# A change to a kernel

A Trainium2 kernel in Tile for eight cores. Each change is traced through the code before it is run; then its result is given, and at the end why.

## The inputs

From the reference program:

~~~python
D_MODEL = 1024
BATCH = 1
SEQ = 256
DEPTH = 2
CHUNK = 64
Q_BLOCK = 128
EPS = 1e-6
ROPE_BASE = 10000.0
RET_HEADS = 4
RET_DK = 128
RET_DV = 256
RET_QK = RET_HEADS * RET_DK
RET_V = RET_HEADS * RET_DV
LRU_WIDTH = D_MODEL
LRU_BLOCKS = 8
LRU_BW = LRU_WIDTH // LRU_BLOCKS
CONV_W = 4
LRU_C = 8.0
FOX_HEADS = 8
FOX_DH = 128
FOX_W = FOX_HEADS * FOX_DH
D_FF = 4 * D_MODEL
N_BRANCH = 3
SPLITS = (RET_QK, RET_QK, RET_V, RET_V, LRU_WIDTH, LRU_WIDTH, FOX_W, FOX_W, FOX_W, FOX_HEADS, N_BRANCH * D_MODEL)
D_IN = 2 * RET_QK + 2 * RET_V + 2 * LRU_WIDTH + 3 * FOX_W + FOX_HEADS + N_BRANCH * D_MODEL
kernel_name = 'chunk_causal_hybrid_retention_rglru_fox_block'
_drawn_inputs = setup_float32
def setup_float32(seed: int = 0) -> dict:
    key = jax.random.key(0)
    ks = jax.random.split(key, 28)
    f32 = jnp.float32
    L, D = DEPTH, D_MODEL
    def nrm(k, shape, scale):
        return jax.random.normal(k, shape, f32) * scale
    a0 = jax.random.uniform(ks[14], (L, LRU_WIDTH), f32, 0.9, 0.999)
    s = a0 ** (1.0 / LRU_C)
    lam = jnp.log(s) - jnp.log1p(-s)
    return {
        'x': nrm(ks[0], (BATCH, SEQ, D), 1.0),
        'c': nrm(ks[1], (BATCH, D), 1.0),
        'ada_w': nrm(ks[2], (L, D, 6 * D), D ** -0.5),
        'ada_b': nrm(ks[3], (L, 6 * D), 0.02),
        'norm_pre_mix': 1.0 + nrm(ks[4], (L, D), 0.05),
        'norm_post_mix': 1.0 + nrm(ks[5], (L, D), 0.05),
        'norm_pre_mlp': 1.0 + nrm(ks[6], (L, D), 0.05),
        'norm_post_mlp': 1.0 + nrm(ks[7], (L, D), 0.05),
        'w_in': nrm(ks[8], (L, D, D_IN), D ** -0.5),
        'conv_w': nrm(ks[9], (L, CONV_W, LRU_WIDTH), CONV_W ** -0.5),
        'conv_b': nrm(ks[10], (L, LRU_WIDTH), 0.02),
        'lru_w_a': nrm(ks[11], (L, LRU_BLOCKS, LRU_BW, LRU_BW), LRU_BW ** -0.5),
        'lru_b_a': nrm(ks[12], (L, LRU_WIDTH), 0.02),
        'lru_w_x': nrm(ks[13], (L, LRU_BLOCKS, LRU_BW, LRU_BW), LRU_BW ** -0.5),
        'lru_b_x': nrm(ks[15], (L, LRU_WIDTH), 0.02),
        'lru_lambda': lam,
        'fox_b_f': jax.random.uniform(ks[16], (L, FOX_HEADS), f32, 1.0, 5.0),
        'ret_w_o': nrm(ks[17], (L, RET_V, D), RET_V ** -0.5),
        'lru_w_o': nrm(ks[18], (L, LRU_WIDTH, D), LRU_WIDTH ** -0.5),
        'fox_w_o': nrm(ks[19], (L, FOX_W, D), FOX_W ** -0.5),
        'w_out': nrm(ks[20], (L, D, D), D ** -0.5),
        'mlp_w1': nrm(ks[21], (L, D, D_FF), D ** -0.5),
        'mlp_w2': nrm(ks[22], (L, D_FF, D), D_FF ** -0.5),
    }
def setup_float32(seed=0):
    import zlib
    import numpy as np
    out = dict(_drawn_inputs(seed))
    spreads = {}
    factors = {'conv_b': 3.109, 'lru_b_a': 34.473, 'lru_b_x': 8.0}
    for name, (base, spread) in spreads.items():
        noise = np.random.default_rng([zlib.crc32(name.encode()), seed]).standard_normal(out[name].shape)
        drawn = base * np.exp(spread * noise) if base else spread * noise
        out[name] = jnp.asarray(drawn.astype(out[name].dtype))
    for name, factor in factors.items():
        out[name] = (out[name] * factor).astype(out[name].dtype)
    return out
def setup_inputs():
    return {k: jnp.asarray(v).astype(jnp.bfloat16) for k, v in setup_float32(0).items()}
~~~

## The kernel

This version passes the check below.

~~~python
import numpy as np
from concourse import mybir
import concourse.bass as bass
BF = mybir.dt.bfloat16
F32 = mybir.dt.float32
AF = mybir.ActivationFunctionType
ALU = mybir.AluOpType
AX = mybir.AxisListType
S, D, L, NCORE = 256, 1024, 2, 8
EPS = 1e-6
CLAMP = 40.0
GC = 2.0 * 0.7978845608028654
def input_shard_spec():
    return {}
def _bf16(a):
    import ml_dtypes
    return np.ascontiguousarray(a.astype(ml_dtypes.bfloat16))
def _consts():
    p = np.arange(128)
    ident = np.eye(128)
    rot = np.zeros((128, 128))
    for d in range(64):
        rot[d, d + 64] = -1.0
        rot[d + 64, d] = 1.0
    inv = (10000.0 ** (-np.arange(64, dtype=np.float32) / 64)).astype(np.float32)
    ang = np.arange(S, dtype=np.float32)[None, :] * inv[:, None]
    cos = np.concatenate([np.cos(ang)] * 2, axis=0)
    sin = np.concatenate([np.sin(ang)] * 2, axis=0)
    same = (p[:, None] // 8 == p[None, :] // 8).astype(np.float64)
    cb = np.concatenate([ident, rot.T, cos, sin, same / D], axis=1)
    t = np.arange(S)
    dec = np.zeros((8, 128, 386))
    for c in range(8):
        lg = np.log(1.0 - 2.0 ** (-5.0 - c // 2))
        dt = np.abs(t[:, None] - t[None, :])
        ok = (t[:, None] // 64) <= (t[None, :] // 64)
        m = np.where(ok, np.exp(dt * lg), 0.0) * 128 ** -0.5
        dec[c, :, :256] = m[:128]
        dec[c, :, 256:384] = m[128:, 128:]
        dec[c, :, 384 + c % 2] = 1.0
    return _bf16(cb), _bf16(dec.reshape(1024, 386))
def kernel(tc, ins, outs):
    nc = tc.nc
    cbn, decn = _consts()
    cb_d = nc.inline_tensor(cbn, name="c_bf")
    dec_d = nc.inline_tensor(decn, name="c_dec")
    sync, act, dve, pool_e, pe = nc.sync, nc.scalar, nc.vector, nc.gpsimd, nc.tensor
    groups = [list(range(NCORE))]
    with tc.sbuf_pool(name="sb", bufs=1) as sb, tc.psum_pool(name="ps", bufs=1) as pp:
        def T(shape, dt, name, tag=None, bufs=1):
            return sb.tile(shape, dt, name=name, tag=tag or name, bufs=bufs)
        def tmp(name, dt=F32, n=256):
            return T([128, n], dt, name, tag=f"tmp{n}{'f' if dt == F32 else 'b'}", bufs=9 if n == 256 else 8)
        def col(name, n=1):
            return T([128, n], F32, name, tag=f"col{n}", bufs=16)
        def big():
            return pp.tile([128, 512], F32, name="big", tag="big", bufs=4)
        def sm():
            return pp.tile([128, 512], F32, name="sm", tag="sm", bufs=2)
        zt = T([128, 512], BF, "zt")
        dve.memset(zt[:], 0.0)
        last = [None]
        def mm(*a, **k):
            last[0] = pe.matmul(*a, **k)
            return last[0]
        def spin(n, after=True):
            d = pp.tile([128, 512], F32, name="spin", tag="spin", bufs=1)
            if after:
                with tc.issue_after(last[0].ins):
                    for _ in range(n):
                        pe.matmul(d[:], zt[:, 0:128], zt[:], start=True, stop=True)
            else:
                for _ in range(n):
                    pe.matmul(d[:], zt[:, 0:128], zt[:], start=True, stop=True)
        def smb():
            return pp.tile([128, 1024], BF, name="smb", tag="sm", bufs=2)
        cb = T([128, 896], BF, "cb")
        xn_in = [T([128, D], BF, f"xin{t}") for t in range(2)]
        for t in range(2):
            act.dma_start(out=xn_in[t][:], in_=ins["x"][0][t * 128:(t + 1) * 128, :])
        sync.dma_start(out=cb[:, 0:128], in_=cb_d[:, 0:128])
        rowA = T([96, 128], BF, "rowA")
        pool_e.dma_start(out=rowA[:], in_=ins["ada_b"].rearrange("l (r p) -> (l r) p", p=128))
        rowB = T([80, 128], BF, "rowB")
        for i, nm in enumerate(("norm_pre_mix", "norm_post_mix", "norm_pre_mlp", "norm_post_mlp")):
            pool_e.dma_start(out=rowB[16 * i:16 * i + 16, :], in_=ins[nm].rearrange("l (r p) -> (l r) p", p=128))
        act.preload_act_table_set("natural_log_exp_and_others")
        pid = nc.sync.partition_id()
        pida = nc.gpsimd.partition_id()
        cf = T([128, 256], F32, "cf")
        selj = T([128, 8, 128], BF, "selj")
        dec = T([128, 386], BF, "dec")
        tom = T([128, 384], BF, "tom")
        ident, rotT, cos, sin = cb[:, 0:128], cb[:, 128:256], cb[:, 256:512], cb[:, 512:768]
        tri, ones, mask = (tom[:, i * 128:(i + 1) * 128] for i in range(3))
        triones = tom[:, 0:256]
        grp, identf = cf[:, 0:128], cf[:, 128:256]
        idpar = T([128, 2, 128], BF, "idpar")
        modrx = [T([128, 8, n], F32, f"modrx{i}") for i, n in enumerate((16, 16, 16, 16, 32))]
        hT = {i: [T([128, 128, 8], BF, f"hT{i}{t}") for t in range(2)] for i in (1, 2, 3)}
        yT = [[T([128, 8, 256], BF, f"yT{l}{b}") for b in range(3)] for l in range(L)]
        rx = [[T([128, D], BF, f"rx{i}{t}") for t in range(2)] for i in range(4)]
        fin = [T([128, 8, 128], BF, f"fin{t}") for t in range(2)]
        flat = lambda ls: [a for b in ls for a in b]
        shared = [t[:] for t in modrx + flat(hT.values()) + flat(yT) + flat(rx) + fin]
        hist = []
        def load(out, in_):
            i = sync.dma_start(out=out, in_=in_)
            if len(hist) >= 4:
                tc.add_manual_dep(i.ins, hist[-4].ins.name,
                                  mybir.DependencyInfo(mybir.DependencyClass.Sync, mybir.DependencyReason.DATA),
                                  reason="load depth")
            hist.append(i)
        c128 = pid * 128
        W, ada = {}, {}
        smr = T([16, 128], BF, "smr")
        bf = T([128, L], BF, "bf")
        xb = [T([128, 128], BF, f"xb{t}") for t in range(2)]
        pend = {}
        def later(g, fn):
            pend.setdefault(g, []).append(fn)
        def release(g, after=None):
            n0 = len(hist)
            for fn in pend.pop(g, ()):
                fn()
            if after is not None and len(hist) > n0:
                tc.add_manual_dep(hist[n0].ins, after.ins.name,
                                  mybir.DependencyInfo(mybir.DependencyClass.Sync, mybir.DependencyReason.DATA),
                                  reason="load group")
        def load_ada(l, ch):
            a = T([128, 2048], BF, f"ada{l}{ch}", tag="ada", bufs=3)
            for q in range(2):
                load(a[:, q * 1024:(q + 1) * 1024],
                     ins["ada_w"][l][bass.ds(pid * 128, 128), ch * 2048 + q * 1024:ch * 2048 + (q + 1) * 1024])
            ada[l, ch] = a
        small = sync.dma_start
        cT = T([128, 1], BF, "cT")
        small(out=cT[:], in_=ins["c"].rearrange("b (p o) -> (b p) o", o=1)[bass.ds(pid * 128, 128), :])
        load_ada(0, 0)
        def load_cols(l, nm, src, off, n=128):
            w = T([128, 8, n], BF, f"w{nm}{l}", tag=f"w{nm}")
            v = src.rearrange("(k p) n -> p k n", p=128)
            for q in range(2):
                load(w[:, 4 * q:4 * q + 4, :], v[:, 4 * q:4 * q + 4, bass.ds(off, n)])
            W[l, nm] = w
        def load_smalls():
            ad = pool_e.dma_start
            ad(out=smr[0:8, :], in_=ins["conv_w"].rearrange("l w c -> (l w) c")[:, bass.ds(pida * 128, 128)])
            for i, nm in enumerate(["conv_b", "lru_b_a", "lru_b_x", "lru_lambda"]):
                ad(out=smr[8 + 2 * i:10 + 2 * i, :], in_=ins[nm][:, bass.ds(pida * 128, 128)])
            for q in range(L):
                ad(out=bf[:, q:q + 1], in_=ins["fox_b_f"][q][bass.ds(pida, 1)].partition_broadcast(128))
        def load_consts():
            load(cb[:, 128:896], cb_d[:, 128:896])
            load(dec[:], dec_d[:][bass.ds(pid * 128, 128), :])
        def load_xb():
            for t in range(2):
                small(out=xb[t][:], in_=ins["x"][0].rearrange("s (j f) -> (s j) f", j=8)[bass.ds(pid * 128 + t * 1024, 128), :])
        win_off = {"lx": 3072, "fq": 5120, "fk": 6144, "ly": 4096, "rg": 2048, "g0": 8200, "g1": 9224, "g2": 10248}
        wo_nm = {"o0": "ret_w_o", "o1": "lru_w_o", "o2": "fox_w_o"}
        def load_one(l, nm):
            win = ins["w_in"][l]
            wv = win.rearrange("(k p) n -> p k n", p=128)
            if nm in win_off:
                load_cols(l, nm, win, pid * 128 + win_off[nm])
            elif nm in ("rq", "rk"):
                load_cols(l, nm, win, (pid // 2) * 128 + (512 if nm == "rk" else 0))
            elif nm in wo_nm:
                load_cols(l, nm, ins[wo_nm[nm]][l], pid * 128)
            elif nm == "a":
                wa = T([128, 2, 128], BF, f"wa{l}", tag="wa")
                for i, n_ in enumerate(["lru_w_a", "lru_w_x"]):
                    load(wa[:, i, :], ins[n_][l].rearrange("b i o -> (b i) o")[bass.ds(pid * 128, 128), :])
                W[l, "a"] = wa
            elif nm == "vf":
                W[l, "v"] = wvt = T([128, 8, 386], BF, f"wv{l}", tag="wv")
                load(wvt[:, :, 384:385], wv[:, :, bass.ds(pid + 8192, 1)])
            elif nm == "v":
                wvt = W[l, "v"]
                for q in range(2):
                    load(wvt[:, 4 * q:4 * q + 4, 0:128], wv[:, 4 * q:4 * q + 4, bass.ds(pid * 128 + 7168, 128)])
                for q in range(2):
                    load(wvt[:, 4 * q:4 * q + 4, 128:384], wv[:, 4 * q:4 * q + 4, bass.ds((pid // 2) * 256 + 1024, 256)])
            elif nm == "out":
                wo = T([128, D], BF, f"wout{l}", tag="wout")
                load(wo[:], ins["w_out"][l][bass.ds(pid * 128, 128), :])
                W[l, "out"] = wo
            elif nm in ("1a", "1b"):
                if nm == "1a":
                    W[l, "1"] = T([128, 8, 512], BF, f"w1{l}", tag="w1")
                for q in ((0, 1) if nm == "1a" else (2, 3)):
                    load(W[l, "1"][:, 2 * q:2 * q + 2, :], ins["mlp_w1"][l].rearrange("(k p) n -> p k n", p=128)[:, 2 * q:2 * q + 2, bass.ds(pid * 512, 512)])
            elif nm == "2":
                w2 = T([128, 4, D], BF, f"w2{l}", tag="w2")
                for q in range(4):
                    load(w2[:, q, :], ins["mlp_w2"][l][bass.ds(pid * 512 + q * 128, 128), :])
                W[l, "2"] = w2
            else:
                load_ada(l, int(nm[-1]))
        def queue(g, l, nms):
            for nm in nms.split():
                later(g, lambda nm=nm: load_one(l, nm))
        queue("start", 0, "lx fq fk a vf v")
        later("start", load_consts)
        queue("start", 0, "rq rk rg ly g2 g0 ada1 g1 o2 o0 o1 out ada2")
        later("start", load_xb)
        queue("start", 0, "1a")
        queue("mix", 0, "1b 2")
        queue("up", 1, "ada0 lx fq fk")
        queue("down0", 1, "a vf")
        queue("down1", 1, "v rq")
        queue("h0", 1, "rk")
        queue("next", 1, "ly rg g2 g0 ada1 ada2 g1 o2 o0 o1 out")
        queue("mix1", 1, "1a 1b 2")
        release("start")
        epst = T([128, 1], F32, "epst")
        dve.memset(epst[:], EPS)
        c40 = T([128, 1], F32, "c40")
        dve.memset(c40[:], CLAMP)
        tiny = T([128, 1], F32, "tiny")
        dve.memset(tiny[:], 1e-18)
        def sigm(dst, z, n):
            act.activation(dst, z, AF.Exp, scale=-1.0)
            act.activation(dst, dst, AF.Ln, bias=1.0)
            act.activation(dst, dst, AF.Exp, scale=-1.0)
        E0 = mybir.EngineType
        order0 = tc.manual_schedule(engines={E0.PE, E0.Activation, E0.DVE})
        order0.__enter__()
        cz = col("cz")
        dve.tensor_scalar(cz[:], cT[:], -CLAMP, None, ALU.max)
        csg = col("csg")
        sigm(csg[:], cz[:], 1)
        cs = T([128, 1], BF, "cs")
        dve.tensor_tensor(cs[:], csg[:], cT[:], ALU.mult)
        adabT = T([128, L, 48], F32, "adabT")
        gT = T([128, 4, L, 8], F32, "gT")
        gidx = {1: 0, 2: 1, 4: 2, 5: 3}
        n_sems = 5 + 6 + 6 + 8 + 2
        with tc.collective(replica_groups=groups, shared_outs=shared, sems=n_sems) as cc:
            sem_i = [0]
            def xchg(dst, src, **kw):
                s = cc.sems[sem_i[0]]
                sem_i[0] += 1
                inc = cc.remote_dma_broadcast_einops(dst, src, remote_sem=s, **kw)
                cc.wait_inc(s, inc, acquire=[dst])
            def gather(dst, src):
                xchg(dst, src, repeat="R p f -> S p R f")
            mod, Mcol = {}, {}
            def mods_send(i, l, v0, nv):
                n = 8 * nv
                ps = sm()
                for m in range(n):
                    cc_ = (v0 * 8 + m) * 128
                    a = ada[l, cc_ // 2048]
                    mm(ps[:, m:m + 1], a[:, cc_ % 2048:cc_ % 2048 + 128], cs[:], start=True, stop=True)
                if i == 0:
                    spin(12)
                def fin_():
                    mp = T([128, n], F32, f"mp{i}")
                    dve.tensor_copy(mp[:], ps[:, :n])
                    gather(modrx[i][:], mp[:])
                return fin_
            def mods_recv(i, l, v0, nv):
                n = 8 * nv
                M = T([128, nv, 8], F32, f"M{i}")
                mt = T([128, n], F32, f"mt{i}")
                dve.tensor_reduce(mt[:], modrx[i][:].rearrange("p r f -> p f r"), axis=AX.X, op=ALU.add)
                dve.tensor_tensor(M[:].rearrange("p v j -> p (v j)"), mt[:], adabT[:, l, v0 * 8:v0 * 8 + n], ALU.add)
                for m in range(nv):
                    v = v0 + m
                    if v in (1, 4):
                        dve.scalar_tensor_tensor(M[:, m, :], M[:, m, :], 1.0, gT[:, gidx[v], l, :], ALU.add, ALU.mult)
                    elif v in (2, 5):
                        dve.tensor_tensor(M[:, m, :], M[:, m, :], gT[:, gidx[v], l, :], ALU.mult)
                    Mcol[l, v] = M[:, m, :]
            mexp = {}
            def mods_spread(l, vs):
                for v in vs:
                    e = mexp[l, v] = T([128, 16, 8], F32, "mexp", bufs=4)
                    dve.tensor_copy(e[:], Mcol[l, v].unsqueeze(1).to_broadcast([128, 16, 8]))
            def mods_expand(l, vs):
                p3 = sm()
                o = T([128, len(vs), 128], F32, f"mod{l}{vs[0]}")
                for i, v in enumerate(vs):
                    pe.transpose(p3[:, i * 128:(i + 1) * 128], mexp[l, v][:].rearrange("p i j -> p (i j)"), identf)
                    mod[l, v] = o[:, i, :]
                act.copy(o[:].rearrange("p v f -> p (v f)"), p3[:, 0:len(vs) * 128])
            spin(10, False)
            mods_out = mods_send(0, 0, 0, 2)
            ss = col("xss", 2)
            jk = T([128, D], BF, "xsq", tag="part", bufs=2)
            act.activation(jk[:], xn_in[0][:], AF.Square, accum_out=ss[:, 0:1])
            jk = T([128, D], BF, "xsq", tag="part", bufs=2)
            dve.scalar_tensor_tensor(jk[:], xn_in[1][:], 1.0, xn_in[1][:], ALU.mult, ALU.mult, accum_out=ss[:, 1:2])
            mods_out()
            xr = col("xr", 2)
            act.activation(xr[:], ss[:], AF.Ln, scale=1.0 / D, bias=epst[:])
            act.activation(xr[:], xr[:], AF.Exp, scale=-0.5)
            xnb = xn_in
            dve.tensor_scalar(xnb[0][:], xnb[0][:], xr[:, 0:1], None, ALU.mult)
            dve.tensor_scalar(xnb[1][:], xnb[1][:], xr[:, 1:2], None, ALU.mult)
            load_smalls()
            pool_e.memset(tom[:], 1.0)
            pool_e.memset(mask, 0.0)
            pool_e.affine_select(tri, tri, pattern=[[1, 128]], base=0, channel_multiplier=-1, compare_op=ALU.is_ge, fill=0.0)
            pool_e.affine_select(mask, mask, pattern=[[-1, 128]], base=0, channel_multiplier=1, compare_op=ALU.is_ge, fill=-1e30)
            pool_e.memset(selj[:], 0.0)
            for r in range(8):
                pool_e.affine_select(selj[:], selj[:], pattern=[[-1, 8], [1, 128]], base=128 * r, channel_multiplier=-8,
                                     compare_op=ALU.not_equal, fill=1.0)
            pAB = smb()
            pe.transpose(pAB[:, 0:96], rowA[:], ident[:96, :96])
            pe.transpose(pAB[:, 128:208], rowB[:], ident[:80, :80])
            dve.tensor_copy(adabT[:], pAB[:, 0:96].rearrange("p (l r) -> p l r", l=L))
            dve.tensor_copy(gT[:], pAB[:, 128:192].rearrange("p (g l r) -> p g l r", g=4, l=L))
            ptxs = []
            for t in range(2):
                for u in range(2):
                    ptx = big()[:, 0:256].bitcast(BF)
                    for j in range(4):
                        pe.transpose(ptx[:, j * 128:(j + 1) * 128], xnb[t][:, (4 * u + j) * 128:(4 * u + j + 1) * 128], ident)
                    ptxs.append(ptx)
            mods_recv(0, 0, 0, 2)
            h0 = []
            for t in range(2):
                hh = []
                for u in range(2):
                    h = T([128, 4, 128], BF, f"h0{t}{u}")
                    for j in range(4):
                        A, B = (Mcol[0, v][:, 4 * u + j:4 * u + j + 1] for v in (1, 0))
                        src = ptxs[2 * t + u][:, j * 128:(j + 1) * 128]
                        if u:
                            act.activation(h[:, j, :], src, AF.Identity, scale=A, bias=B)
                        else:
                            dve.tensor_scalar(h[:, j, :], src, A, B, ALU.mult, ALU.add)
                    hh.append(h)
                h0.append(hh)
            ptv = smb()
            pe.transpose(ptv[:, 0:16], smr[:], ident[:16, :16])
            vec = T([128, 16], F32, "vec")
            dve.tensor_copy(vec[:], ptv[:, 0:16])
            lam = vec[:, 14:16]
            lab = col("lab", 2)
            dve.scalar_tensor_tensor(lab[:], lam, -1.0, lam, ALU.mult, ALU.max)
            act.activation(lab[:], lab[:], AF.Exp, scale=-1.0)
            act.activation(lab[:], lab[:], AF.Ln, bias=1.0)
            lmn = col("lmn", 2)
            dve.tensor_scalar(lmn[:], lam, 0.0, None, ALU.min)
            sp = col("lsp", 2)
            dve.tensor_tensor(sp[:], lab[:], lmn[:], ALU.subtract)
            n8 = T([128, L], F32, "n8")
            dve.tensor_scalar(n8[:], sp[:], -8.0, None, ALU.mult)
            n16 = T([128, L], F32, "n16")
            dve.tensor_scalar(n16[:], sp[:], -16.0, None, ALU.mult)
            bff = T([128, L], F32, "bff")
            dve.tensor_copy(bff[:], bf[:])
            cdiag = T([128, 8, 128], BF, "cdiag")
            dve.tensor_copy(identf, ident)
            for i in range(8):
                dve.tensor_scalar(cdiag[:, i, :], ident, vec[:, i:i + 1], None, ALU.mult)
            order0.__exit__(None, None, None)
            x = [T([128, 128], F32, f"x0{t}") for t in range(2)]
            def load_x():
                for t in range(2):
                    dve.tensor_copy(x[t][:], xb[t][:])
            def rsqrt(src):
                lv = col("lv")
                act.activation(lv[:], src, AF.Ln, bias=epst[:])
                r = col("rr")
                act.activation(r[:], lv[:], AF.Exp, scale=-0.5)
                return r
            def sumsq(dst, src):
                jk = T([128, 128], BF, "sqj", bufs=2)
                act.activation(jk[:], src, AF.Square, accum_out=dst)
            def ms_init(xs):
                out = []
                for xt in xs:
                    ss = col("ss0")
                    sumsq(ss[:], xt[:])
                    p1 = sm()
                    pe.matmul(p1[:, 0:1], grp, ss[:], start=True, stop=True)
                    o = T([128, 1], F32, "ms0", bufs=2)
                    dve.tensor_scalar(o[:], p1[:, 0:1], EPS, None, ALU.add)
                    out.append(o)
                return out
            class Post:
                def __init__(self, rxs, G, xs, ms, nm, nxt=None):
                    self.rxs, self.G, self.xs, self.ms, self.nm, self.nxt = rxs, G, xs, ms, nm, nxt
                    self.p, self.m, self.st, self.p1, self.r1, self.r2, self.hb, self.a, self.sc = ([None, None] for _ in range(9))
                    self.xo, self.mso = [None, None], [None, None]
                def front(self, t, alloc):
                    p = self.p[t] = alloc()
                    for j in range(8):
                        pe.matmul(p[:, 0:128], selj[:, j, :], self.rxs[t][:, j * 128:(j + 1) * 128], start=j == 0, stop=j == 7)
                    s_ = self.st[t] = T([128, 3], F32, "st3", bufs=4)
                    m = self.m[t] = tmp("m", F32, 128)
                    dve.tensor_tensor(m[:], p[:, 0:128], self.G, ALU.mult)
                    sumsq(s_[:, 0:1], p[:, 0:128])
                    if self.nxt:
                        jk = tmp("xmj", BF, 128)
                        dve.scalar_tensor_tensor(jk[:], m[:], 2.0, self.xs[t][:], ALU.mult, ALU.mult, accum_out=s_[:, 1:2])
                        jk = tmp("mmj", BF, 128)
                        dve.scalar_tensor_tensor(jk[:], m[:], 1.0, m[:], ALU.mult, ALU.mult, accum_out=s_[:, 2:3])
                def mean(self, t):
                    n = 3 if self.nxt else 1
                    self.p1[t] = sm()
                    pe.matmul(self.p1[t][:, 0:n], grp, self.st[t][:, 0:n], start=True, stop=True)
                def c_r1(self, t, step=None):
                    if step != 1:
                        self.lv1 = col("lv")
                        act.activation(self.lv1[:], self.p1[t][:, 0:1], AF.Ln, bias=epst[:])
                        if step == 0:
                            return
                    self.r1[t] = col("rr")
                    act.activation(self.r1[t][:], self.lv1[:], AF.Exp, scale=-0.5)
                    if self.nxt:
                        sc = self.sc[t] = T([128, 1], F32, "sc2", bufs=4)
                        dve.tensor_copy(sc[:], self.p1[t][:, 1:2])
                    o = self.xo[t] = T([128, 128], F32 if self.nxt else BF, f"{self.nm}{t}")
                    dve.scalar_tensor_tensor(o[:], self.m[t][:], self.r1[t][:], self.xs[t][:], ALU.mult, ALU.add)
                    if not self.nxt:
                        gather(fin[t][:], o[:])
                def c_a(self, t):
                    a_ = self.a[t] = col("a_")
                    act.activation(a_[:], self.p1[t][:, 2:3], AF.Identity, scale=self.r1[t][:], bias=self.sc[t][:])
                def c_xa(self, t):
                    x_ = self.m[t] = tmp("xa", F32, 128)
                    dve.tensor_tensor(x_[:], self.xo[t][:], self.nxt[0], ALU.mult)
                def c_r2(self, t):
                    lv = col("lv2")
                    act.activation(lv[:], self.a[t][:], AF.Ln, scale=self.r1[t][:], bias=self.ms[t][:])
                    r = self.r2[t] = col("r2")
                    act.activation(r[:], lv[:], AF.Exp, scale=-0.5)
                def c_h(self, t):
                    h = self.hb[t] = tmp("hb", BF, 128)
                    dve.scalar_tensor_tensor(h[:], self.m[t][:], self.r2[t][:], self.nxt[1], ALU.mult, ALU.add)
                def c_ms(self, t):
                    b_ = self.mso[t] = T([128, 1], F32, f"ms{self.nm}{t}")
                    dve.tensor_scalar(b_[:], self.a[t][:], self.r1[t][:], self.ms[t][:], ALU.mult, ALU.add)
                def send(self, t):
                    p2 = smb()
                    pe.transpose(p2[:, 0:128], self.hb[t][:], ident)
                    hs = T([128, 128], BF, "hs", bufs=4)
                    done = act.copy(hs[:], p2[:, 0:128])
                    gather(self.nxt[2][t][:].rearrange("p (r i) j -> p r (i j)", r=8), hs[:])
                    return done
                def pair(self):
                    self.c_r1(0)
                    self.c_a(0)
                    self.c_r1(1, 0)
                    self.c_r2(0)
                    self.c_xa(0)
                    self.c_r1(1, 1)
                    self.c_h(0)
                    self.c_a(1)
                    self.c_xa(1)
                    self.c_r2(1)
                    self.send(0)
                    self.c_h(1)
                    done = self.send(1)
                    for t in range(2):
                        self.c_ms(t)
                    return done
            def a2a(part, dst):
                xchg(dst[:], part[:], rearrange="R (S i) f -> S (R i) f")
            def layer(l, x, ms, H, nat):
                w = lambda nm: W[l, nm]
                def tok(h, k):
                    return h[k // 4][:, k % 4, :] if nat else h[:, :, k]
                def proj(ps, nm, t, c0):
                    o = ps[:, c0 + t * 128:c0 + (t + 1) * 128]
                    for k in range(8):
                        pe.matmul(o, w(nm)[:, k, :], tok(H[t], k), start=k == 0, stop=k == 7)
                E = mybir.EngineType
                order = tc.manual_schedule(engines={E.PE, E.Activation, E.DVE})
                order.__enter__()
                both = lambda ps, nm, c0: [proj(ps, nm, t, c0) for t in range(2)]
                pL = pp.tile([128, 512], F32, name="pl", tag="pl", bufs=1)
                pA = big()
                for t in range(2):
                    proj(pL, "lx", t, 0)
                    proj(pA, "fq", t, 0)
                    proj(pA, "fk", t, 256)
                    if t == 0 and not nat:
                        spin(1, False)
                xp = T([128, 260], BF, "xp")
                dve.memset(xp[:, 0:3], 0.0)
                act.copy(xp[:, 3:259], pL[:, 0:256])
                kf = T([128, 256], BF, "kf")
                dve.tensor_copy(kf[:], pA[:, 256:512])
                qf = T([128, 256], BF, "qf")
                act.mul(qf[:], pA[:, 0:256], 128 ** -0.5)
                pU = sm()
                for i in range(4):
                    pe.matmul(pU[:, 0:256], cdiag[:, l * 4 + i, :], xp[:, i:i + 256], start=i == 0, stop=i == 3)
                ub = T([128, 256], BF, "ub")
                act.activation(ub[:], pU[:, 0:256], AF.Identity, bias=vec[:, 8 + l:9 + l])
                if l == 0:
                    par = col("par", 2)
                    dve.tensor_copy(par[:], dec[:, 384:386])
                    for a in range(2):
                        dve.tensor_scalar(idpar[:, a, :], ident, par[:, a:a + 1], None, ALU.mult)
                    dve.tensor_copy(grp, cb[:, 768:896])
                vf = T([128, 2, 128], BF, "vf")
                vr = T([128, 2, 256], BF, "vr")
                z = T([128, 2], F32, "z")
                zl = T([128, 512], F32, "zl", tag="z512")
                for t in range(2):
                    pv = big()
                    for k in range(8):
                        pe.matmul(pv[:, 0:385], tok(H[t], k), w("v")[:, k, 0:385], start=k == 0, stop=k == 7)
                    dve.tensor_scalar(z[:, t:t + 1], pv[:, 384:385], bff[:, l:l + 1], None, ALU.add)
                    if t == 0:
                        pZ = sm()
                        for i in range(2):
                            pe.matmul(pZ[:, 256 * i:256 * i + 256], w("a")[:, i, :], ub[:], start=True, stop=True)
                        act.copy(vf[:, t, :], pv[:, 0:128])
                        act.copy(vr[:, t, :], pv[:, 128:384])
                        for i in range(2):
                            dve.tensor_scalar(zl[:, 256 * i:256 * i + 256], pZ[:, 256 * i:256 * i + 256],
                                              vec[:, 10 + 2 * i + l:11 + 2 * i + l], -CLAMP, ALU.add, ALU.max)
                        el = T([128, 512], F32, "el")
                        act.activation(el[:], zl[:], AF.Exp, scale=-1.0)
                    pv1 = pv
                az = col("az", 2)
                dve.scalar_tensor_tensor(az[:], z[:], -1.0, z[:], ALU.mult, ALU.max)
                act.activation(az[:], az[:], AF.Exp, scale=-1.0)
                lz = col("lz", 2)
                act.activation(lz[:], az[:], AF.Ln, bias=1.0)
                mz = col("mz", 2)
                dve.tensor_scalar(mz[:], z[:], 0.0, None, ALU.min)
                act.activation(el[:], el[:], AF.Ln, bias=1.0)
                act.copy(vf[:, 1, :], pv1[:, 0:128])
                nlf = col("nlf", 2)
                dve.tensor_tensor(nlf[:], lz[:], mz[:], ALU.subtract)
                hi = T([128, 2], BF, "hi")
                nb = T([128, 2, 2, 128], BF, "nb")
                lo = col("lo", 2)
                dve.tensor_copy(hi[:], nlf[:])
                for t in range(2):
                    dve.tensor_scalar(nb[:, t, 0, :], ones, nlf[:, t:t + 1], None, ALU.mult)
                dve.tensor_tensor(lo[:], nlf[:], hi[:], ALU.subtract)
                for t in range(2):
                    dve.tensor_scalar(nb[:, t, 1, :], ones, lo[:, t:t + 1], None, ALU.mult)
                act.copy(vr[:, 1, :], pv1[:, 128:384])
                rr = tmp("r")
                act.activation(rr[:], el[:, 0:256], AF.Exp, scale=-1.0)
                pR = big()
                for t in range(2):
                    proj(pR, "rq", t, 0)
                    proj(pR, "rk", t, 256)
                P = T([128, 384], BF, "P")
                rs = col("rs", 2)
                ri = col("ri", 2)
                nm = col("nm", 2)
                sc_ = []
                for t in range(2):
                    n = 128 * (t + 1)
                    s_ = sm()
                    sc_.append(s_)
                    pe.matmul(s_[:, :n], qf[:, t * 128:(t + 1) * 128], kf[:, :n], start=True, stop=False)
                    pe.matmul(s_[:, n - 128:n], ident, mask, start=False, stop=False)
                    for e in range(2):
                        pe.matmul(s_[:, :n], nb[:, 0, e, :], triones[:, :n], start=False, stop=not t and e == 1)
                    if t:
                        for e in range(2):
                            pe.matmul(s_[:, 128:256], nb[:, 1, e, :], tri, start=False, stop=e == 1)
                qk = T([128, 512], BF, "qk")
                act.copy(qk[:], pR[:])
                pRo = big()
                pe.matmul(pRo[:], rotT, qk[:], start=True, stop=True)
                b2 = lambda a: a.unsqueeze(1).to_broadcast([128, 2, 256])
                r3 = lambda a: a.rearrange("p (a n) -> p a n", a=2)
                t1 = T([128, 2, 256], BF, "rt1")
                pool_e.tensor_tensor(t1[:], r3(qk[:]), b2(cos), ALU.mult)
                for t in range(2):
                    n = 128 * (t + 1)
                    dve.tensor_reduce(nm[:, t:t + 1], sc_[t][:, :n], axis=AX.X, op=ALU.max, negate=True)
                for t in range(2):
                    n, o0 = 128 * (t + 1), 128 * t
                    act.activation(P[:, o0:o0 + n], sc_[t][:, :n], AF.Exp, bias=nm[:, t:t + 1], accum_out=rs[:, t:t + 1])
                t2 = T([128, 2, 256], BF, "rt2")
                dve.tensor_tensor(t2[:], r3(pRo[:]), b2(sin), ALU.mult)
                for t in range(2):
                    n, o0 = 128 * (t + 1), 128 * t
                    dve.reciprocal(ri[:, t:t + 1], rs[:, t:t + 1])
                    dve.tensor_scalar(P[:, o0:o0 + n], P[:, o0:o0 + n], ri[:, t:t + 1], None, ALU.mult)
                qkr = T([128, 2, 256], BF, "qkr")
                dve.tensor_tensor(qkr[:], t1[:], t2[:], ALU.add)
                a2 = tmp("a2")
                act.activation(a2[:], rr[:], AF.Exp, scale=n16[:, l:l + 1])
                w1m = tmp("w1m")
                pool_e.tensor_scalar(w1m[:], a2[:], -1.0, 1.0, ALU.mult, ALU.add)
                av = tmp("av")
                act.activation(av[:], rr[:], AF.Exp, scale=n8[:, l:l + 1])
                ly = pL[:, 256:512]
                pG = big()
                pT = smb()
                both(pG, "rg", 0)
                for i in range(3):
                    pe.transpose(pT[:, i * 128:(i + 1) * 128], P[:, i * 128:(i + 1) * 128], ident)
                PT = T([128, 384], BF, "PT")
                act.copy(PT[:], pT[:, 0:384])
                lw = tmp("lw")
                act.activation(lw[:], w1m[:], AF.Ln, bias=tiny[:])
                pS0 = sm()
                pe.matmul(pS0[:, 0:256], qkr[:, 1, 0:128], qkr[:, 0, :], start=True, stop=True)
                pe.matmul(pS0[:, 256:384], qkr[:, 1, 128:256], qkr[:, 0, 128:256], start=True, stop=True)
                proj(pL, "ly", 0, 256)
                sT = T([128, 384], BF, "sT")
                dve.tensor_tensor(sT[:], pS0[:, 0:384], dec[:, 0:384], ALU.mult)
                pO = sm()
                pe.matmul(pO[:, 0:256], vf[:, 0, :], PT[:, 0:256], start=True, stop=False)
                pe.matmul(pO[:, 128:256], vf[:, 1, :], PT[:, 256:384], start=False, stop=True)
                yfox = T([128, 256], BF, "yfox")
                act.copy(yfox[:], pO[:, 0:256])
                gather(yT[l][2][:], yfox[:])
                cm = tmp("cm")
                dve.scalar_tensor_tensor(cm[:], lw[:], 0.5, el[:, 256:512], ALU.mult, ALU.subtract)
                sgr = tmp("sgr")
                act.activation(sgr[:], pG[:, 0:256], AF.Relu, bias=c40[:])
                gx = tmp("gx")
                act.activation(gx[:], cm[:], AF.Exp)
                uu = tmp("uu")
                pool_e.tensor_tensor(uu[:], gx[:], ub[:], ALU.mult)
                act.activation(sgr[:], sgr[:], AF.Exp, scale=-1.0, bias=c40[:])
                pRO = [big(), big()]
                mv = T([128, 2, 2], F32, "bmv", bufs=2)
                for t in range(2):
                    o = pRO[t][:, 0:256]
                    pe.matmul(o, sT[:, t * 128:(t + 1) * 128], vr[:, 0, :], start=True, stop=t == 0)
                    if t:
                        pe.matmul(o, sT[:, 256:384], vr[:, 1, :], start=False, stop=True)
                    st = T([128, 6], F32, "bst", bufs=2)
                    dve.bn_stats(st[:], o)
                    dve.bn_aggr(mv[:, t, :], st[:])
                proj(pL, "ly", 1, 256)
                both(pG, "g2", 256)
                pg = big()
                both(pg, "g0", 0)
                mods_out = mods_send(4, 1, 2, 4) if l else mods_send(1, 0, 2, 2)
                rlv = col("rlv", 2)
                act.activation(rlv[:], mv[:, :, 1], AF.Ln, bias=epst[:])
                act.activation(rlv[:], rlv[:], AF.Exp, scale=-0.5)
                y2 = tmp("y2")
                act.activation(y2[:], ly, AF.Square, scale=0.044715 ** 0.5)
                act.activation(sgr[:], sgr[:], AF.Ln, bias=1.0)
                g2 = T([128, 256], F32, "tg2")[:]
                act.activation(g2, pG[:, 256:512], AF.Relu, bias=c40[:])
                act.activation(sgr[:], sgr[:], AF.Exp, scale=-1.0)
                act.activation(g2, g2, AF.Exp, scale=-1.0, bias=c40[:])
                yn = T([128, 2, 256], BF, "yn")
                for t in range(2):
                    dve.tensor_scalar(yn[:, t, :], pRO[t][:, 0:256], mv[:, t, 0:1], rlv[:, t:t + 1],
                                      ALU.subtract, ALU.mult)
                yc = tmp("yc")
                dve.scalar_tensor_tensor(yc[:], y2[:], 1.0, ly, ALU.add, ALU.mult)
                zc = tmp("zc")
                dve.tensor_scalar(zc[:], yc[:], GC, -CLAMP, ALU.mult, ALU.max)
                sgl = tmp("sgl")
                act.activation(sgl[:], zc[:], AF.Exp, scale=-1.0)
                act.activation(g2, g2, AF.Ln, bias=1.0)
                act.activation(sgl[:], sgl[:], AF.Ln, bias=1.0)
                act.activation(g2, g2, AF.Exp, scale=-1.0)
                act.activation(sgl[:], sgl[:], AF.Exp, scale=-1.0)
                mods_out()
                pRT = sm()
                for t in range(2):
                    for a in range(2):
                        pe.matmul(pRT[:, t * 128:(t + 1) * 128], yn[:, t, a * 128:(a + 1) * 128], idpar[:, a, :],
                                  start=a == 0, stop=a == 1)
                srg = tmp("srg")
                dve.tensor_tensor(srg[:], sgr[:], pG[:, 0:256], ALU.mult)
                yret = T([128, 256], BF, "yret")
                dve.tensor_tensor(yret[:], pRT[:, 0:256], srg[:], ALU.mult)
                gather(yT[l][0][:], yret[:])
                both(pg, "g1", 256)
                hs = tmp("hscan")
                dve.tensor_tensor_scan(hs[:], av[:], uu[:], 0.0, ALU.mult, ALU.add)
                yh = tmp("yh")
                dve.tensor_tensor(yh[:], hs[:], ly, ALU.mult)
                ylru = T([128, 256], BF, "ylru")
                dve.tensor_tensor(ylru[:], sgl[:], yh[:], ALU.mult)
                gather(yT[l][1][:], ylru[:])
                t01 = T([128, 512], F32, "tg01")
                tg = {0: t01[:, 0:256], 1: t01[:, 256:512], 2: g2}
                dve.tensor_scalar(t01[:], pg[:], -CLAMP, None, ALU.max)
                sigm(t01[:], t01[:], 512)
                first = (2, 3, 4, 5) if l else (2, 3)
                mods_recv(4 if l else 1, l, 2, len(first))
                mods_spread(l, first)
                def partial(t, lhs_fn, rhs_fn, ks, nk, pt_, po):
                    for c, (lo_, hi_) in enumerate(((0, 512), (512, 768), (768, 1024))):
                        for k in ks:
                            pe.matmul(po[c][:, 0:hi_ - lo_], lhs_fn(k, t), rhs_fn(k, lo_, hi_), start=k == 0, stop=k == nk - 1)
                        if ks[-1] == nk - 1:
                            if c == 1:
                                dve.tensor_copy(pt_[:, lo_:hi_], po[c][:, 0:hi_ - lo_])
                            else:
                                done = act.copy(pt_[:, lo_:hi_], po[c][:, 0:hi_ - lo_])
                    return done if ks[-1] == nk - 1 else None
                def pbuf(nm, t):
                    return T([128, D], BF, f"{nm}{t}", tag="part", bufs=2)
                mg = [T([128, 128], BF, f"mg{t}") for t in range(2)]
                acc = [None, None]
                wo_ = lambda k, c0, c1: w("out")[:, c0:c1]
                for b in (2, 0, 1):
                    for t in range(2):
                        po = sm() if b == 1 else big()
                        ts = slice(t * 128, (t + 1) * 128)
                        for r in range(8):
                            pe.matmul(po[:, 0:128], w(f"o{b}")[:, r, :], yT[l][b][:, r, ts], start=r == 0, stop=r == 7)
                        m = tmp(f"mb", F32, 128)
                        dve.tensor_tensor(m[:], tg[b][:, ts], po[:, 0:128], ALU.mult)
                        if acc[t] is None:
                            acc[t] = m
                        else:
                            na = mg[t] if b == 1 else tmp("acc", F32, 128)
                            dve.tensor_tensor(na[:], acc[t][:], m[:], ALU.add)
                            acc[t] = na
                    if b != 1:
                        spin(4 if b == 2 else 1, False)
                for t in range(2):
                    pt_ = pbuf("pmix", t)
                    done = partial(t, lambda k, t: mg[t][:], wo_, (0,), 1, pt_, [big(), big(), big()] if t == 0 else [big(), sm(), sm()])
                    a2a(pt_, rx[2 * l][t])
                release("mix1" if l else "mix", done)
                if l == 0:
                    mods_send(2, 0, 4, 2)()
                mods_expand(l, first)
                if l == 0:
                    load_x()
                    ms = ms_init(x)
                spin(3, False)
                h2 = hT[2 * l + 1]
                pm = Post(rx[2 * l], mod[l, 2], x, ms, f"x2{l}", True)
                pm.front(0, big)
                pm.front(1, big)
                if l == 0:
                    mods_recv(2, 0, 4, 2)
                    mods_spread(0, (4, 5))
                    mods_expand(0, (4, 5))
                for t in range(2):
                    pm.mean(t)
                spin(6, False)
                pm.nxt = (mod[l, 4], mod[l, 3], h2)
                done = pm.pair()
                if l == 0:
                    release("up", done)
                spin(3, False)
                x2, ms2 = pm.xo, pm.mso
                f1 = [[T([128, 2, 128], BF, f"f1{t}{u}") for u in range(2)] for t in range(2)]
                pf = [[big(), big()], [big(), big()]]
                def up(t, u):
                    for q in range(2):
                        for k in range(8):
                            c0 = (2 * u + q) * 128
                            pe.matmul(pf[t][u][:, q * 128:(q + 1) * 128], w("1")[:, k, c0:c0 + 128], h2[t][:, :, k],
                                      start=k == 0, stop=k == 7)
                    r_ = T([128, 256], BF, "relu", bufs=2)
                    act.activation(r_[:], pf[t][u][:, 0:256], AF.Relu)
                    dve.tensor_tensor(f1[t][u][:].rearrange("p a n -> p (a n)"), r_[:], r_[:], ALU.mult)
                fl = lambda k, t: f1[t][k // 2][:, k % 2, :]
                w2_ = lambda k, c0, c1: w("2")[:, k, c0:c1]
                up(0, 0)
                up(0, 1)
                up(1, 0)
                if l == 0:
                    mods_send(3, 1, 0, 2)()
                pt_ = pbuf("pffn", 0)
                done = partial(0, fl, w2_, range(4), 4, pt_, [sm(), sm(), pL])
                a2a(pt_, rx[2 * l + 1][0])
                if l == 0:
                    release("down0", done)
                up(1, 1)
                pt_ = pbuf("pffn", 1)
                po = [big(), big(), big()]
                partial(1, fl, w2_, (0, 1), 4, pt_, po)
                if l == 0:
                    mods_recv(3, 1, 0, 2)
                    mods_spread(1, (1, 0))
                done = partial(1, fl, w2_, (2, 3), 4, pt_, po)
                a2a(pt_, rx[2 * l + 1][1])
                if l == 0:
                    release("down1", done)
                    mods_expand(1, (1, 0))
                pm = Post(rx[2 * l + 1], mod[l, 5], x2, ms2, f"x3{l}", l == 0)
                pm.front(0, big)
                pm.mean(0)
                pm.c_r1(0)
                if l == 0:
                    spin(4, False)
                    pm.nxt = (mod[1, 1], mod[1, 0], hT[2])
                    pm.c_a(0)
                    pm.c_xa(0)
                    pm.front(1, big)
                    pm.c_r2(0)
                    pm.c_h(0)
                    release("h0", pm.send(0))
                    pm.mean(1)
                    pm.c_ms(0)
                    spin(3, False)
                    pm.c_r1(1)
                    pm.c_a(1)
                    pm.c_xa(1)
                    pm.c_r2(1)
                    pm.c_h(1)
                    release("next", pm.send(1))
                    pm.c_ms(1)
                else:
                    pm.front(1, big)
                    pm.mean(1)
                    pm.c_r1(1)
                order.__exit__(None, None, None)
                return pm.xo, pm.mso
            x, ms = layer(0, x, None, h0, True)
            layer(1, x, ms, hT[2], False)
        o = outs[0].rearrange("b (t r i) (j f) -> t (i j) r (b f)", t=2, r=8, j=8)
        for t in range(2):
            (sync, act)[t].dma_start(out=o[t], in_=fin[t][:])
~~~

## The check

Each version is built for the chip and then run in the instruction-level simulator with its race detector on. The run must end, and the outputs must be finite and agree with the reference within bounds. A version can fail by a data race, a semaphore race, a deadlock, NaN or inf, wrong values, a read of memory that it has not written, or a refusal by the build. The simulator fills memory that was never written with NaN and refuses most reads of bytes that still belong to an earlier tile. Tile gives a tile its slot at its first write; tiles of one tag take their slots in the order in which the code first writes them, while other ready work may be reordered; a deadlock over slots is found when the kernel is built.

## Change 1, to the kernel above

~~~diff
--- before.py
+++ after.py
@@ -204,8 +204,7 @@
         later("start", load_consts)
         queue("start", 0, "rq rk rg ly g2 g0 ada1 g1 o2 o0 o1 out ada2")
         later("start", load_xb)
-        queue("start", 0, "1a")
-        queue("mix", 0, "1b 2")
+        queue("mix", 0, "1a 1b 2")
         queue("up", 1, "ada0 lx fq fk")
         queue("down0", 1, "a vf")
         queue("down1", 1, "v rq")
@@ -278,8 +277,8 @@
                 for v in vs:
                     e = mexp[l, v] = T([128, 16, 8], F32, "mexp", bufs=4)
                     dve.tensor_copy(e[:], Mcol[l, v].unsqueeze(1).to_broadcast([128, 16, 8]))
-            def mods_expand(l, vs):
-                p3 = sm()
+            def mods_expand(l, vs, p3=None):
+                p3 = p3 or sm()
                 o = T([128, len(vs), 128], F32, f"mod{l}{vs[0]}")
                 for i, v in enumerate(vs):
                     pe.transpose(p3[:, i * 128:(i + 1) * 128], mexp[l, v][:].rearrange("p i j -> p (i j)"), identf)
@@ -405,6 +404,9 @@
                     n = 3 if self.nxt else 1
                     self.p1[t] = sm()
                     pe.matmul(self.p1[t][:, 0:n], grp, self.st[t][:, 0:n], start=True, stop=True)
+                    if self.nxt:
+                        sc = self.sc[t] = T([128, 1], F32, "sc2", bufs=4)
+                        dve.tensor_copy(sc[:], self.p1[t][:, 1:2])
                 def c_r1(self, t, step=None):
                     if step != 1:
                         self.lv1 = col("lv")
@@ -413,9 +415,6 @@
                             return
                     self.r1[t] = col("rr")
                     act.activation(self.r1[t][:], self.lv1[:], AF.Exp, scale=-0.5)
-                    if self.nxt:
-                        sc = self.sc[t] = T([128, 1], F32, "sc2", bufs=4)
-                        dve.tensor_copy(sc[:], self.p1[t][:, 1:2])
                     o = self.xo[t] = T([128, 128], F32 if self.nxt else BF, f"{self.nm}{t}")
                     dve.scalar_tensor_tensor(o[:], self.m[t][:], self.r1[t][:], self.xs[t][:], ALU.mult, ALU.add)
                     if not self.nxt:
@@ -444,11 +443,12 @@
                     done = act.copy(hs[:], p2[:, 0:128])
                     gather(self.nxt[2][t][:].rearrange("p (r i) j -> p r (i j)", r=8), hs[:])
                     return done
-                def pair(self):
+                def pair(self, rest):
                     self.c_r1(0)
                     self.c_a(0)
                     self.c_r1(1, 0)
                     self.c_r2(0)
+                    rest()
                     self.c_xa(0)
                     self.c_r1(1, 1)
                     self.c_h(0)
@@ -730,21 +730,24 @@
                 mods_expand(l, first)
                 if l == 0:
                     load_x()
-                    ms = ms_init(x)
                 spin(3, False)
                 h2 = hT[2 * l + 1]
                 pm = Post(rx[2 * l], mod[l, 2], x, ms, f"x2{l}", True)
                 pm.front(0, big)
                 pm.front(1, big)
                 if l == 0:
+                    pm.ms = ms_init(x)
+                for t in range(2):
+                    pm.mean(t)
+                if l == 0:
                     mods_recv(2, 0, 4, 2)
                     mods_spread(0, (4, 5))
-                    mods_expand(0, (4, 5))
-                for t in range(2):
-                    pm.mean(t)
                 spin(6, False)
-                pm.nxt = (mod[l, 4], mod[l, 3], h2)
-                done = pm.pair()
+                def rest():
+                    if l == 0:
+                        mods_expand(0, (4, 5), pp.tile([128, 512], F32, name="pl", tag="pl", bufs=1))
+                    pm.nxt = (mod[l, 4], mod[l, 3], h2)
+                done = pm.pair(rest)
                 if l == 0:
                     release("up", done)
                 spin(3, False)
~~~

### Trace

1. Hunks in order.
 a. Load queue: layer 0's `"1a"` moves from group `"start"` to the head of group `"mix"`; touches tag `w1` and the `load` chain.
 b. `mods_expand` gains a parameter `p3`; default is still `sm()`.
 c. `Post.mean` now also writes `sc` (tag `sc2`, bufs 4) from `p1[t][:, 1:2]`.
 d. `c_r1` loses that same write.
 e. `pair` takes `rest` and calls it after `c_r2(0)`, before `c_xa(0)`.
 f. In `layer`: `ms_init` moves after both `front` calls and is stored in `pm.ms`; `mean` for both t moves before `mods_recv(2, ...)`; the `(4, 5)` expansion moves into `rest`, on a new tile of tag `pl`, bufs 1; `pm.nxt` is set there.

2. Hunk a. Does layer 0's `w("1")` exist before `up` reads it? `release("mix1" if l else "mix", done)` runs at trace time before `up(0, 0)`, and `queue("mix", 0, "1a 1b 2")` keeps `1a` first, so `W[0, "1"] = T([128, 8, 512], ...)` is created before `1b` indexes it. q = 0, 1 write k slices 0:2 and 2:4; q = 2, 3 write 4:6 and 6:8. All eight k slices are written. The first of these loads now carries a dependency on `done`, an activation copy of `pmix`, which needs nothing from `w1`. No cycle there; the loads just start later.

3. Hunks c and d. Who writes `sc` before `c_a` reads `self.sc[t][:]`? `mean(t)` writes it directly after the `p1[t]` matmul, and every `c_a(t)` follows a `mean(t)`. When `nxt` is truthy the matmul has n = 3, so column 1 exists. In the mix `Post`, `nxt` is `True` during `mean`; in layer 0's second `Post` it is also `True` at `mean(0)` and a tuple at `mean(1)`. In layer 1's second `Post`, `nxt` is `False`, so no `sc` is written and `c_a` is not called. The `sc2` tag has 4 slots; two tiles live per `Post`. Closed by the unconditional `mean` before `c_a`.

4. Hunk f, `ms`. Layer 0 enters with `ms` None, and `Post(...)` stores None; is `self.ms` read before it is replaced? `front` and `mean` do not read `self.ms`; `c_r2` and `c_ms` do, both inside `pair`, after `pm.ms = ms_init(x)`. The later code uses `ms2 = pm.mso`. In layer 1 `ms` is passed in as a list. Closed.

5. `sm` slots (2) around the new order in layer 0. First writes: `mods_send(2)`'s `ps`, `mods_expand(l, first)`'s `p3`, two `ms_init` tiles, then `p1[0]`, `p1[1]`. `ps` is last read by `tensor_copy(mp...)`; `p3` by `act.copy`; each `ms_init` tile by its `tensor_scalar` on DVE before the next. So `p1[0]` and `p1[1]` take both slots without a wait on anything later. They stay live until `c_a(0)` and `c_a(1)` read `p1[t][:, 2:3]`. `send(0)` takes an `sm` slot after `c_a(1)`, when `p1[0]` is finished. A default `sm()` inside `rest` would have to share these slots, which explains the separate tile.

6. `pm.nxt` timing. Is the tuple in place when first indexed? `c_r1(0)`, `c_a(0)`, `c_r1(1, 0)`, `c_r2(0)` test only its truth; `c_xa(0)` indexes `self.nxt[0]` after `rest()`. In layer 0 `mod[0, 4]` and `mod[0, 3]` both exist then: 3 came from `mods_recv(1, 0, 2, 2)` with `first = (2, 3)`, 4 from the call in `rest`. `mexp[0, 4]` and `mexp[0, 5]` are written by `mods_spread` before `pair`. Closed.

7. The new `pl` tile. PSUM holds `big` 4, `sm` 2, `pl` 1 and `spin` 1: eight tiles, each padded to one 2 KiB bank, so all eight banks are taken and `pl` has exactly one slot. The layer's first tile there is `pL = pp.tile([128, 512], F32, name="pl", tag="pl", bufs=1)`, first written by `proj(pL, "lx", t, 0)`. Question: is `pL` finished when `rest` asks for the slot?

8. Accessors of layer 0's `pL` in code order: the `lx` projections; `act.copy(xp[:, 3:259], pL[:, 0:256])`; `proj(pL, "ly", 0, 256)` and `proj(pL, "ly", 1, 256)`; through `ly = pL[:, 256:512]` the `y2`, `yc` and `yh` operations. These all precede `rest`. The list does not end there. After the mix `pair`, the MLP contains `done = partial(0, fl, w2_, range(4), 4, pt_, [sm(), sm(), pL])`. That line is not in the diff. In `partial`, c = 2 covers columns 768 to 1024: four matmuls (k = 0..3) write `pL[:, 0:256]`, and `act.copy(pt_[:, 768:1024], po[2][:, 0:256])` reads it. So the old handle is used again after the new tile.

9. Order of the two uses. The new tile's first write is `pe.transpose(p3[:, 0:128], mexp[0, 4]...)` in `rest`, on PE. A tile's slot becomes free when its release runs, and the release depends on all accessors of the tile. Hence this transpose waits for the release of `pL`, which waits for the c = 2 matmuls and copy of `partial(0, ...)`. Those matmuls sit later on PE, and the region is under `tc.manual_schedule(engines={E.PE, E.Activation, E.DVE})`, which holds PE to code order.

10. Could another order dissolve the cycle? The data also forbids it: `partial(0, ...)` needs `f1[0][u]`, which needs `h2[0]` in `up(0, u)`; `h2[0]` arrives from `send(0)`, from `hb[0]`, from `c_h(0)`, which reads `mod[0, 3]` and the `m[0]` made by `c_xa(0)` from `mod[0, 4]`. `mod[0, 4]` is exactly what the `act.copy` out of the new `pl` tile produces. So the transpose needs the slot, the slot needs `partial(0)`, and `partial(0)` needs the transpose. Moving instructions on any engine leaves the loop closed.

11. Layer 1 does not enter the `if l == 0` of `rest`, so it requests no second `pl` tile before its own `partial`. In layer 0 the request happens unconditionally on every core. The operands themselves are legal: fp32 transposes of 128 columns into two ranges of one bank, evacuated by ScalarE, and the Trainium skill's PSUM page allows ScalarE to read PSUM.

12. Weighing: the load move, `sc` move, `ms` move and `nxt` timing all hold. The `pl` request conflicts with the surviving use of `pL` in the down projection, on every schedule, and slot allocation would meet it before anything is simulated. Stale data or a bank conflict would need the slot handed over while `pL` still has accessors, which the release rule rules out. The forecast is a slot deadlock found at build.

Verdict before the run: it deadlocks (chance of passing: 3 in 100).

### Result

The version deadlocked.

~~~text
concourse.bass_interp.DeadlockException: Deadlock detected!
Tile pl_1052 (needed by I-1054, InstMatmult from kernel.py::284) is waiting for a slot of tag 'pl' (without tag= or offset=, a tile's tag is its name) of pool 'ps' (bufs=1); all of that tag's slots are held by pl_418.
If the tiles on a line above must be live at the same time, raise bufs= for their tag or give some of them another tag.
Core 0, ins I-1055, InstMatmult from kernel.py::284 deadlocked waiting for instruction I-1054, InstMatmult from kernel.py::284 to start in instruction I-1055
Core 0, ins I-1056, InstTensorCopy from kernel.py::286 deadlocked waiting for instruction I-1054, InstMatmult from kernel.py::284 to complete in instruction I-1056
Core 0, ins I-1056, InstTensorCopy from kernel.py::286 deadlocked waiting for instruction I-1055, InstMatmult from kernel.py::284 to complete in instruction I-1056
Core 0, ins I-1058, InstTensorTensor from kernel.py::427 deadlocked waiting for instruction I-1056, InstTensorCopy from kernel.py::286 to complete in instruction I-1058
Core 0, ins I-1060, InstActivation from kernel.py::417 deadlocked waiting for instruction I-1056, InstTensorCopy from kernel.py::286 to start in instruction I-1060
Core 0, ins I-1062, InstTensorScalarPtr from kernel.py::419 deadlocked waiting for instruction I-1060, InstActivation from kernel.py::417 to complete in instruction I-1062
Core 0, ins I-1062, InstTensorScalarPtr from kernel.py::419 deadlocked waiting for instruction I-1058, InstTensorTensor from kernel.py::427 to start in instruction I-1062
Core 0, ins I-1064, InstTensorScalarPtr from kernel.py::435 deadlocked waiting for instruction I-1058, InstTensorTensor from kernel.py::427 to complete in instruction I-1064
Core 0, ins I-1064, InstTensorScalarPtr from kernel.py::435 deadlocked waiting for instruction I-1062, InstTensorScalarPtr from kernel.py::419 to start in instruction I-1064
Core 0, ins I-1066, InstActivation from kernels/tile_own_96e2eb
~~~

## Trying a fix

Steps 7 to 10 found this fault: `pl_1052` is the tile that `rest` requests, `pl_418` is layer 0's `pL`, and I-1054 is the first transpose, from line 284. The repair must drop the second request; passing `pL` itself keeps the expansion off `sm`.

~~~diff
--- before.py
+++ after.py
@@ -746,5 +746,5 @@
                 def rest():
                     if l == 0:
-                        mods_expand(0, (4, 5), pp.tile([128, 512], F32, name="pl", tag="pl", bufs=1))
+                        mods_expand(0, (4, 5), pL)
                     pm.nxt = (mod[l, 4], mod[l, 3], h2)
                 done = pm.pair(rest)
~~~

No second `pl` slot is requested before the down projection. The earlier accesses of `pL` end at `yh`; the two transposes write columns 0 to 255, `act.copy` reads them, and `partial` later overwrites them with `start=k == 0`. Tile orders these accesses of one tile. The new risk is a fault hidden behind the build stop, such as in the two `sm` slots or the moved `ms_init`; the recount shows none, so a pass is likely. Chance of passing: 93 in 100.

The patched version passed the check.

The pass confirms that reusing `pL` removes the slot deadlock and that the moved lines hold together in the check; the patched version was not run on a chip, and no run tested a hunk alone. The patch cures the fault and gives up only the separate tile. "The repair must drop the second request" is too strong: a fresh `pl` tile in `partial`, in place of `pL`, would also end the old handle at `yh`.

## Why change 1 failed

The deciding rule is Tile's slot handling: a tile asks for its slot at its first write, and a slot is freed only after every accessor of the tile that holds it. Before the change these lines were protected because `mods_expand` took `sm()`, so tag `pl` had one tile per layer, and in layer 0 nothing asked for its slot between the gate reads and the down projection.

On a chip. The build stops while the instructions are being ordered, so no program exists and nothing reaches a chip.

The trace in hindsight. The forecast was right. Steps 7 to 9 decided it: one `pl` slot, and `pL` written and read again by `partial(0, ...)` after `rest`. Step 10 closed the data loop through `mod[0, 4]`, so no reordering could free it. The message settles the holder and the waiter; its printed part breaks off before `partial`, so that end of the loop rests on the code. The load, `sc` and `ms` moves, found sound in steps 2 to 4, stand unchanged in the patched version, which passed.

To carry over. When a change allocates a further tile of a tag whose slots may all be held, look past the new request for any later use of the older handles. Check whether such a use depends on the new tile's result, or is kept behind the new tile's first write by a fixed engine order.
